# A change to a kernel

A Trainium2 kernel in Tile. Each change is traced through the code before it is run; then its result is given, and at the end why.

## The inputs

From the reference program:

~~~python
D_MODEL = 1024
BATCH = 1
SEQ = 512
DEPTH = 2
HEAD_DIM = 64
N_TOK_HEADS = 12
N_KV_HEADS = 3
GQA_GROUP = N_TOK_HEADS // N_KV_HEADS
N_MEM_HEADS = 4
N_MEM = 256
Q_W = N_TOK_HEADS * HEAD_DIM
KV_W = N_KV_HEADS * HEAD_DIM
QM_W = N_MEM_HEADS * HEAD_DIM
IN_W = Q_W + 2 * KV_W + QM_W
MIX_WIDTH = Q_W + QM_W
D_FF = -(-8 * D_MODEL // (3 * 256)) * 256
N_MIXERS = 3
BLOCK = 128
A_RADIUS = 128
C_GROUPS = ((128, 1), (512, 4), (2048, 16))
ROPE_THETA = 500000.0
ROPE_DIMS = HEAD_DIM // 4
AXIAL_THETA = 10000.0
GRID_W = 64
EPS = 1e-6
N_A = (DEPTH + 2) // N_MIXERS
N_B = (DEPTH + 1) // N_MIXERS
ATTN_SCALE = HEAD_DIM ** -0.5
kernel_name = 'hybrid_interleaved_window_axial_dilated_encoder'
_drawn_inputs = setup_inputs
def setup_inputs(seed: int = 0) -> dict:
    key = jax.random.key(seed)
    ks = jax.random.split(key, 14)
    nrm = jax.random.normal
    f32 = jnp.float32
    return {
        'x': nrm(ks[0], (BATCH, SEQ, D_MODEL), f32),
        'mem': nrm(ks[1], (BATCH, N_MEM, D_MODEL), f32),
        'mem_norm_g': 1.0 + 0.02 * nrm(ks[2], (D_MODEL,), f32),
        'w_in': nrm(ks[3], (DEPTH, D_MODEL, IN_W), f32) * D_MODEL ** -0.5,
        'w_mem_kv': nrm(ks[4], (DEPTH, D_MODEL, 2 * QM_W), f32) * D_MODEL ** -0.5,
        'w_o': nrm(ks[5], (DEPTH, MIX_WIDTH, D_MODEL), f32) * MIX_WIDTH ** -0.5,
        'g_mix_pre': 1.0 + 0.02 * nrm(ks[6], (DEPTH, D_MODEL), f32),
        'g_mix_post': 1.0 + 0.02 * nrm(ks[7], (DEPTH, D_MODEL), f32),
        'attn_sink': 0.5 * nrm(ks[8], (N_A, N_TOK_HEADS), f32),
        'qk_norm_g': 1.0 + 0.02 * nrm(ks[9], (N_B, 2, HEAD_DIM), f32),
        'w_gate_up': nrm(ks[10], (DEPTH, D_MODEL, 2 * D_FF), f32) * D_MODEL ** -0.5,
        'w_down': nrm(ks[11], (DEPTH, D_FF, D_MODEL), f32) * D_FF ** -0.5,
        'g_ffn_pre': 1.0 + 0.02 * nrm(ks[12], (DEPTH, D_MODEL), f32),
        'g_ffn_post': 1.0 + 0.02 * nrm(ks[13], (DEPTH, D_MODEL), f32),
    }
def setup_inputs(seed=0):
    import zlib
    import numpy as np
    out = dict(_drawn_inputs(seed))
    spreads = {}
    factors = {'mem_norm_g': 4.064,
     'attn_sink': 64.0,
     'qk_norm_g': 8.0,
     'g_ffn_pre': 2.764,
     'g_ffn_post': 3.769}
    for name, (base, spread) in spreads.items():
        noise = np.random.default_rng([zlib.crc32(name.encode()), seed]).standard_normal(out[name].shape)
        drawn = base * np.exp(spread * noise) if base else spread * noise
        out[name] = __import__('jax').numpy.asarray(drawn.astype(out[name].dtype))
    for name, factor in factors.items():
        out[name] = (out[name] * factor).astype(out[name].dtype)
    return out
~~~

## The kernel

This version passes the check below.

~~~python
from contextlib import ExitStack
import numpy as np
import concourse.bass as bass
from concourse import mybir
F32 = mybir.dt.float32
F32R = mybir.dt.float32r
AF = mybir.ActivationFunctionType
OP = mybir.AluOpType
AX = mybir.AxisListType
P = 128
S = 512
NT = S // P
D = 1024
KD = D // P
DEPTH = 2
NH = 12
NG = 3
NMH = 4
HD = 64
NMEM = 256
DFF = 2816
NF = DFF // P
EPS = 1e-6
NPART = 2
BIG = 1e37
PACE = [dict(lag=1.75, vlag=0.514, jstep=0.2, kstep=0.5, klag=0.9, qoff=0.0, qlag=0.55, late=2.1),
        dict(lag=1.75, vlag=0.52, jstep=0.21, kstep=0.322, klag=1.386, qoff=0.0, qlag=0.868, late=1.541)]
def _unit_layout(w, k0, nk, c0, nc_):
    v = w[k0 * P:(k0 + nk) * P, c0:c0 + nc_].reshape(nk, P, nc_)
    return v.transpose(1, 0, 2).reshape(P, nk * nc_)
def _pack(w_in, w_mem_kv, w_o, w_gate_up, w_down):
    wkv = np.empty((DEPTH, 4, P, 768), np.float32)
    wq = np.empty((DEPTH, 4, 2, P, 1024), np.float32)
    wm = np.empty((DEPTH, 4, P, 1024), np.float32)
    wo = np.empty((DEPTH, 2, KD // 2, P, 1024), np.float32)
    wgu = np.empty((DEPTH, NF, 2, P, 1024), np.float32)
    wd = np.empty((DEPTH, 2, NF // 2, P, 1024), np.float32)
    for l in range(DEPTH):
        for u in range(4):
            wkv[l, u] = _unit_layout(w_in[l], 2 * u, 2, 768, 384)
            wm[l, u] = _unit_layout(w_mem_kv[l], 2 * u, 2, 0, 512)
        for c in range(4):
            c0 = 256 * c if c < 3 else 1152
            for u in range(2):
                wq[l, c, u] = _unit_layout(w_in[l], 4 * u, 4, c0, 256)
        for h in range(2):
            for u in range(KD // 2):
                wo[l, h, u] = _unit_layout(w_o[l], 2 * u, 2, 512 * h, 512)
            for u in range(NF // 2):
                wd[l, h, u] = _unit_layout(w_down[l], 2 * u, 2, 512 * h, 512)
        for f in range(NF):
            for b in range(2):
                wgu[l, f, b] = _unit_layout(w_gate_up[l], 0, KD, b * DFF + f * P, P)
    return dict(wkv=wkv, wq=wq, wm=wm, wo=wo, wgu=wgu, wd=wd)
def _tables():
    ident = np.eye(P, dtype=np.float32)
    r = np.arange(P)[:, None]
    c = np.arange(P)[None, :]
    mask = np.zeros((P, 3 * P), np.float32)
    mask[:, :P] = np.where(c >= r, 0.0, BIG)
    mask[:, 2 * P:] = np.where(c <= r, 0.0, BIG)
    def tab(pos, n, theta):
        e = (np.arange(0, n, 2, dtype=np.float32) / np.float32(n)).astype(np.float64)
        inv = (np.float64(theta) ** -e).astype(np.float32)
        ang = (pos.astype(np.float32)[:, None] * inv[None, :]).astype(np.float64)
        return np.cos(ang).astype(np.float32), np.sin(ang).astype(np.float32)
    pos = np.arange(S)
    ca, sa = tab(pos, 16, 500000.0)
    cr, sr = tab(pos // 64, 32, 10000.0)
    cc, sc = tab(pos % 64, 32, 10000.0)
    ta = np.stack([np.concatenate([ca, ca], 1), np.concatenate([-sa, sa], 1)])
    tb = np.stack([np.concatenate([cr, cr, cc, cc], 1), np.concatenate([-sr, sr, -sc, sc], 1)])
    ta = ta.reshape(2, NT, P, 16).transpose(2, 0, 1, 3).reshape(P, -1)
    tb = tb.reshape(2, NT, P, 64).transpose(2, 0, 1, 3).reshape(P, -1)
    return dict(ident=ident, mask=mask, ropea=np.ascontiguousarray(ta), ropeb=np.ascontiguousarray(tb))
def _rows(ap, n):
    return bass.AP(tensor=ap.tensor, offset=ap.offset, ap=[[0, P], [1, n]])
class Trunk:
    def __init__(self, tc, a):
        self.tc, self.nc, self.a = tc, tc.nc, a
    def pool(self, stack, name, side="left", **kw):
        return stack.enter_context(self.tc.tile_pool(name=name, bufs=1, side=side, reuse_waits="tile", **kw))
    def psum(self, stack, name):
        return stack.enter_context(self.tc.tile_pool(name=name, bufs=1, space=bass.MemoryType.PSUM,
                                                      reuse_waits="tile"))
    def unit(self, src, dst=None, put=None, x=0, pool=None):
        nc, n = self.nc, src.shape[-1]
        def load():
            raw = self.wraw.tile([P, 1024], F32, tag="raw", name="raw", bufs=3)
            hi, lo = [(pool or self.whl).tile([P, 1024], F32R, tag=z, name=f"w{z}", bufs=4) for z in ("hi", "lo")]
            nc.sync.dma_start(raw[:, :n], src)
            return raw, hi, lo
        def part(t, c0, c1):
            raw, hi, lo = t
            self.split(hi[:, c0:c1], lo[:, c0:c1], raw[:, c0:c1])
        if put is None:
            t = load()
            part(t, 0, n)
            return t[1:]
        box = []
        def first():
            box.append(load())
            dst.append(box[0][1:])
            part(box[0], 0, n // NPART)
        put(x, first)
        for z in range(1, NPART):
            put(x + z / 4, lambda z=z: part(box[0], z * n // NPART, (z + 1) * n // NPART))
    def mm3(self, out, lh, ll, rh, rl, first, last):
        mm = self.nc.tensor.matmul
        mm(out, lh, rh, start=first, stop=False)
        mm(out, lh, rl, start=False, stop=False)
        mm(out, ll, rh, start=False, stop=last)
    def split(self, hi, lo, src):
        self.nc.scalar.activation(hi, src, AF.Copy)
        self.nc.vector.tensor_sub(lo, src, hi.bitcast(F32))
    def split_scaled(self, hi, lo, src, r):
        self.nc.scalar.activation(hi, src, AF.Copy, scale=r)
        self.nc.vector.scalar_tensor_tensor(lo, src, r, hi.bitcast(F32), op0=OP.mult, op1=OP.subtract)
    def rstd(self, r, ss, n):
        g = self.nc.gpsimd
        g.tensor_scalar(r, ss, 1.0 / n, EPS, op0=OP.mult, op1=OP.add)
        g.tensor_tensor(r, r, self.mhalf[:, :r.shape[1]], op=OP.pow)
    def squares(self, x, ss, scratch):
        self.nc.scalar.activation(scratch, x, AF.Square, accum_out=ss)
    def norm_pool(self, stack):
        self.npool = self.pool(stack, "norm", side="right")
    def gain(self, src, tag):
        g = self.npool.tile([P, D], F32, tag=tag, name="gain", bufs=1)
        self.nc.sync.dma_start(g, _rows(src, D))
        return g
    def pre_norm(self, xt, g, his, los, t, scratch, nq=4, rs=None):
        nc = self.nc
        h = self.hbuf.tile([P, D], F32, tag="h", name="h", bufs=1)
        ss = self.small.tile([P, 1], F32, tag="ss", name="ss", bufs=4)
        r = rs[:, t:t + 1] if rs is not None else self.small.tile([P, 1], F32, tag="r", name="r", bufs=4)
        self.squares(xt, ss, scratch)
        self.rstd(r, ss, D)
        if rs is not None:
            nc.vector.tensor_mul(h, xt, g)
        else:
            nc.vector.scalar_tensor_tensor(h, xt, r, g, op0=OP.mult, op1=OP.mult)
        def turn():
            for b in range(2):
                tp = self.tps.tile([P, 4, P], F32, tag="t", name="tp", bufs=2)
                for k in range(4):
                    nc.tensor.transpose(tp[:, k], h[:, (4 * b + k) * P:(4 * b + k + 1) * P], self.ident)
                k0 = 4 * b
                sl = (slice(None), slice(k0 % nq, k0 % nq + 4), slice(t * P, (t + 1) * P))
                self.split(his[k0 // nq][sl], los[k0 // nq][sl], tp)
        return turn
    def scale_rows(self, rs):
        self.rs = rs
        self.rq = self.small.tile([P, NT], F32, tag="rq", name="rq", bufs=2)
        self.nc.gpsimd.tensor_scalar(self.rq, rs, -(HD ** -0.5), 1.0, op0=OP.mult, op1=OP.mult)
    def new_rs(self):
        return self.small.tile([P, NT], F32, tag="rs", name="rs", bufs=3)
    def new_hT(self):
        self.hT = [[self.hp.tile([P, 4, S], F32R, tag=f"h{q}{z}", name="hT", bufs=1) for q in range(2)]
                   for z in range(2)]
        return self.hT
    def hslice(self, z, k, c0, c1):
        return self.hT[z][k // 4][:, k % 4, c0:c1]
    def mk_tiles(self, pool):
        return dict(a=pool.tile([P, NMH, NMEM], F32R, name="kma", tag="kma"),
                    b=pool.tile([P, NMH, NMEM], F32R, name="kmb", tag="kmb"),
                    v=pool.tile([P, 2, NMH, P], F32R, name="vm", tag="vm"))
    def mem_kv(self, l, mk, mT, rs, stage):
        w = []
        def prod(m, st):
            if not w:
                w.extend(self.unit(self.a["wm"][l, u]) for u in range(4))
            ps = self.aps.tile([P, 512], F32, tag="acc", name="ps", bufs=2)
            for k in range(KD):
                ms = (slice(None), k, slice(m * P, (m + 1) * P))
                c = slice((k % 2) * 512, (k % 2) * 512 + 512)
                self.mm3(ps, mT[0][ms], mT[1][ms], w[k // 2][0][:, c], w[k // 2][1][:, c], k == 0, k == KD - 1)
            kv = ps.rearrange("p (z h d) -> p z h d", z=2, d=HD)
            st["k2"] = stage.tile([P, 4, P], F32R, tag="q2", name="k2", bufs=2)
            r = rs[:, m:m + 1]
            self.split_scaled(st["k2"][:, :, :HD], st["k2"][:, :, HD:], kv[:, 0], r)
            self.split_scaled(mk["v"][:, m, :, :HD], mk["v"][:, m, :, HD:], kv[:, 1], r)
        out = []
        for m in range(2):
            st = {}
            out += [lambda m=m, st=st: prod(m, st),
                    lambda m=m, st=st: self.keys(st["k2"], mk["a"], mk["b"], m, 4)]
        return out
    def keys(self, k2, ka, kb, t, n):
        nc = self.nc
        tp = self.tps.tile([P, 4, P], F32, tag="t", name="tp", bufs=2)
        for h in range(n):
            nc.tensor.transpose(tp[:, h], k2[:, h].bitcast(F32), self.ident)
        c = slice(t * P, (t + 1) * P)
        nc.scalar.activation(ka[:, :, c], tp[:, :n], AF.Copy)
        nc.vector.tensor_copy(kb[:HD, :, c], tp[HD:, :n])
        nc.vector.tensor_copy(kb[HD:, :, c], tp[:HD, :n])
    def rope_a(self, x, t, n):
        v = self.nc.vector
        tmp = self.core.tile([P, 4, 16], F32, tag="rt", name="rt", bufs=2)
        cs, sn = self.ropet[:, 0, t], self.ropet[:, 1, t]
        v.tensor_mul(tmp[:, :n, 0:8], x[:, :n, 8:16], sn[:, None, 0:8].to_broadcast([P, n, 8]))
        v.tensor_mul(tmp[:, :n, 8:16], x[:, :n, 0:8], sn[:, None, 8:16].to_broadcast([P, n, 8]))
        v.tensor_mul(x[:, :n, 0:16], x[:, :n, 0:16], cs[:, None, :].to_broadcast([P, n, 16]))
        v.tensor_add(x[:, :n, 0:16], x[:, :n, 0:16], tmp[:, :n])
    def rope_b(self, x, t, n, z):
        nc = self.nc
        v = nc.vector
        tmp = self.core.tile([P, 4, HD], F32, tag="rt", name="rt", bufs=2)
        ss = self.small.tile([P, 4], F32, tag="ss4", name="ss4", bufs=2)
        nc.scalar.activation(tmp[:, :n], x[:, :n], AF.Square)
        v.tensor_reduce(ss[:, :n], tmp[:, :n], axis=AX.X, op=OP.add)
        r = self.small.tile([P, 4], F32, tag="r4", name="r4", bufs=2)
        self.rstd(r[:, :n], ss[:, :n], HD)
        v.tensor_mul(x[:, :n], x[:, :n], r[:, :n, None].to_broadcast([P, n, HD]))
        gc, gs = self.gt[:, z, 0, t], self.gt[:, z, 1, t]
        for b in range(2):
            for h in range(2):
                o = slice(32 * b + 16 * h, 32 * b + 16 * h + 16)
                i = slice(32 * b + 16 * (1 - h), 32 * b + 16 * (1 - h) + 16)
                v.tensor_mul(tmp[:, :n, o], x[:, :n, i], gs[:, None, o].to_broadcast([P, n, 16]))
        v.tensor_mul(x[:, :n], x[:, :n], gc[:, None, :].to_broadcast([P, n, HD]))
        v.tensor_add(x[:, :n], x[:, :n], tmp[:, :n])
    def rope(self, l, x, t, n, z):
        if l == 0:
            self.rope_a(x, t, n)
        else:
            self.rope_b(x, t, n, z)
    def kv_pieces(self, l):
        nc = self.nc
        self.ka = self.core.tile([P, NG, S], F32R, name="ka", tag="ka")
        self.kb = self.core.tile([P, NG, S], F32R, name="kb", tag="kb")
        self.vs = self.core.tile([P, NT, NG, P], F32R, name="vs", tag="vs")
        w = [self.unit(self.a["wkv"][l, u]) for u in range(4)]
        def prod(t, st, u):
            if u == 0:
                st["ps"] = self.aps.tile([P, 512], F32, tag="acc", name="ps", bufs=2)
            ps = st["ps"]
            for k in (2 * u, 2 * u + 1):
                c = slice((k % 2) * 384, (k % 2) * 384 + 384)
                self.mm3(ps[:, :384], self.hslice(0, k, t * P, t * P + P), self.hslice(1, k, t * P, t * P + P),
                         w[u][0][:, c], w[u][1][:, c], k == 0, k == KD - 1)
            if u == 3:
                kv = ps[:, :384].rearrange("p (z h d) -> p z h d", z=2, d=HD)
                r = self.rs[:, t:t + 1]
                self.split_scaled(self.vs[:, t, :, :HD], self.vs[:, t, :, HD:], kv[:, 1], r)
                kx = self.core.tile([P, 4, HD], F32, tag="qx", name="kx", bufs=3)
                nc.scalar.activation(kx[:, :NG], kv[:, 0], AF.Copy, scale=r)
                self.rope(l, kx, t, NG, 1)
                st["k2"] = self.core.tile([P, 4, P], F32R, tag="q2", name="k2", bufs=3)
                self.split(st["k2"][:, :NG, :HD], st["k2"][:, :NG, HD:], kx[:, :NG])
        out = []
        for t in range(NT):
            st = {}
            out.append(([lambda t=t, st=st, u=u: prod(t, st, u) for u in range(4)],
                        lambda t=t, st=st: self.keys(st["k2"], self.ka, self.kb, t, NG)))
        return out
    def q_pieces(self, l, c, qTs, put, x0):
        nc = self.nc
        w = []
        for z in range(2):
            self.unit(self.a["wq"][l, c, z], w, put, x0 - 1.5 + z / 2)
        def prod(t, st, u):
            if c not in qTs:
                qTs[c] = self.core.tile([P, 4, S], F32R, tag="qT", name="qT", bufs=2)
            if u == 0:
                st["ps"] = self.aps.tile([P, 512], F32, tag="acc", name="ps", bufs=2)
            ps = st["ps"]
            for k in (2 * u, 2 * u + 1):
                cs = slice((k % 4) * 256, (k % 4) * 256 + 256)
                self.mm3(ps[:, :256], self.hslice(0, k, t * P, t * P + P), self.hslice(1, k, t * P, t * P + P),
                         w[k // 4][0][:, cs], w[k // 4][1][:, cs], k == 0, k == KD - 1)
            if u == 3:
                qx = self.core.tile([P, 4, HD], F32, tag="qx", name="qx", bufs=3)
                q = ps[:, :256].rearrange("p (h d) -> p h d", d=HD)
                if l == 1 and c < 3:
                    nc.scalar.activation(qx, q, AF.Copy, scale=self.rs[:, t:t + 1])
                else:
                    nc.scalar.activation(qx, q, AF.Copy, scale=self.rq[:, t:t + 1])
                if c < 3:
                    self.rope(l, qx, t, 4, 0)
                st["q2"] = self.core.tile([P, 4, P], F32R, tag="q2", name="q2", bufs=3)
                self.split(st["q2"][:, :, :HD], st["q2"][:, :, HD:], qx)
        def stage(t, st):
            if c:
                tp = self.aps.tile([P, 4, P], F32, tag="acc", name="tp", bufs=2)
            else:
                tp = self.tps.tile([P, 4, P], F32, tag="t", name="tp", bufs=2)
            for h in range(4):
                nc.tensor.transpose(tp[:, h], st["q2"][:, h].bitcast(F32), self.ident)
            nc.scalar.activation(qTs[c][:, :, t * P:(t + 1) * P], tp, AF.Copy)
        out = []
        for t in range(NT):
            st = {}
            out.append(([lambda t=t, st=st, u=u: prod(t, st, u) for u in range(4)],
                        lambda t=t, st=st: stage(t, st)))
        return out
    def score(self, hd, i):
        nc = self.nc
        nk, sink = hd["nk"], hd["sink"]
        if i == 0:
            hd["rng"] = [(max(0, z - 1), min(NT, z + 2)) if sink is not None else (0, nk) for z in range(NT)]
            hd["nm"] = self.small.tile([P, 4], F32, tag="nm", name="nm", bufs=4)
            hd["den"] = self.small.tile([P, 4], F32, tag="den", name="den", bufs=4)
            hd["p"] = []
        nm, den = hd["nm"], hd["den"]
        k0, k1 = hd["rng"][i]
        n = (k1 - k0) * P
        s = self.aps.tile([P, 512], F32, tag="s", name="s", bufs=3)
        qi = hd["q"]()[:, i * P:(i + 1) * P]
        nc.tensor.matmul(s[:, :n], qi, hd["ka"][:, k0 * P:k1 * P], start=True, stop=False)
        nc.tensor.matmul(s[:, :n], qi, hd["kb"][:, k0 * P:k1 * P], start=False, stop=True)
        w = 3 * P if sink is not None else nk * P
        p = self.core.tile([P, w], F32, tag=f"p{nk}", name="p", bufs=self.pbufs[nk])
        src = s
        if sink is not None:
            off = (k0 - i + 1) * P
            nc.vector.tensor_tensor_reduce(p[:, :n], s[:, :n], self.mask[:, off:off + n], scale=1.0,
                                           scalar=self.nsink[:, sink:sink + 1], op0=OP.add, op1=OP.min,
                                           accum_out=nm[:, i:i + 1])
            src = p
        else:
            nc.vector.tensor_reduce(nm[:, i:i + 1], s[:, :n], axis=AX.X, op=OP.min)
        nc.scalar.activation(p[:, :n], src[:, :n], AF.Exp, bias=nm[:, i:i + 1], scale=-1.0,
                             accum_out=den[:, i:i + 1])
        hd["p"].append(p)
        if i < NT - 1:
            return
        rd = self.small.tile([P, 4], F32, tag="rd", name="rd", bufs=4)
        if sink is not None:
            es = self.small.tile([P, 4], F32, tag="es", name="es", bufs=3)
            nc.scalar.activation(es, nm, AF.Exp, bias=self.sink[:, sink:sink + 1], scale=1.0)
            nc.vector.tensor_add(den, den, es)
        nc.vector.reciprocal(rd, den)
        for z, (k0, k1) in enumerate(hd["rng"]):
            n = (k1 - k0) * P
            self.pooled = nc.gpsimd.tensor_scalar(hd["p"][z][:, :n], hd["p"][z][:, :n], rd[:, z:z + 1], 1.0,
                                                  op0=OP.mult, op1=OP.mult)
    def turn(self, hd, j):
        nc = self.nc
        qs = [i for i in range(NT) if hd["rng"][i][0] <= j < hd["rng"][i][1]]
        m = len(qs)
        tp = self.tps.tile([P, 4, P], F32, tag="t", name="tp", bufs=2)
        for z, i in enumerate(qs):
            jj = j - hd["rng"][i][0]
            nc.tensor.transpose(tp[:, z], hd["p"][i][:, jj * P:(jj + 1) * P], self.ident)
        th = self.core.tile([P, 4, P], F32R, tag="th", name="th", bufs=4)
        tl = self.core.tile([P, 4, P], F32R, tag="tl", name="tl", bufs=4)
        self.split(th[:, :m], tl[:, :m], tp[:, :m])
        hd[j] = (qs[0] * P, (qs[-1] + 1) * P, th[:, :m].rearrange("p a b -> p (a b)"),
                 tl[:, :m].rearrange("p a b -> p (a b)"))
    def value(self, hd, j):
        nc = self.nc
        if j == 0:
            hd["o"] = self.aps.tile([P, S], F32, tag="pv", name="o", bufs=1)
        o, hg = hd["o"], hd["hg"]
        c0, c1, th, tl = hd[j]
        last = j == hd["nk"] - 1
        nc.tensor.matmul(o[:, c0:c1], hd["v"][j], th, start=(j == 0), stop=False, skip_group_check=True)
        nc.tensor.matmul(o[:, c0:c1], hd["v"][j], tl, start=False, stop=last, skip_group_check=True)
        if not last:
            return
        odd = hg % 2
        here = slice(HD, P) if odd else slice(0, HD)
        there = slice(0, HD) if odd else slice(HD, P)
        tmp = self.core.tile([P, S], F32, tag="tmp", name="tmp", bufs=2)
        nc.scalar.activation(tmp[here], o[there], AF.Copy)
        nc.vector.tensor_add(self.tok[here, hg // 2], o[here], tmp[here])
    def consts(self, glob, tmp):
        nc, a = self.nc, self.a
        self.ropet = glob.tile([P, 2, NT, 16], F32, name="ropet")
        nc.gpsimd.dma_start(self.ropet.rearrange("p a t d -> p (a t d)"), a["ropea"])
        self.sink = glob.tile([P, NH], F32, name="sink")
        self.nsink = glob.tile([P, NH], F32, name="nsink")
        nc.gpsimd.dma_start(self.sink, _rows(a["attn_sink"], NH))
        nc.gpsimd.tensor_scalar(self.nsink, self.sink, -1.0, 1.0, op0=OP.mult, op1=OP.mult)
        rt = tmp.tile([P, 2, NT, HD], F32, name="ropeb")
        nc.gpsimd.dma_start(rt.rearrange("p a t d -> p (a t d)"), a["ropeb"])
        g = tmp.tile([P, 2, HD], F32, name="qkg")
        nc.gpsimd.dma_start(g.rearrange("p z d -> p (z d)"), _rows(a["qk_norm_g"], 2 * HD))
        nc.gpsimd.tensor_scalar(g[:, 0], g[:, 0], -(HD ** -0.5), 1.0, op0=OP.mult, op1=OP.mult)
        self.gt = glob.tile([P, 2, 2, NT, HD], F32, name="gt")
        for z in range(2):
            nc.gpsimd.tensor_mul(self.gt[:, z, 0], rt[:, 0], g[:, z, None, :].to_broadcast([P, NT, HD]))
            for b in range(2):
                for h in range(2):
                    o = slice(32 * b + 16 * h, 32 * b + 16 * h + 16)
                    i = slice(32 * b + 16 * (1 - h), 32 * b + 16 * (1 - h) + 16)
                    nc.gpsimd.tensor_mul(self.gt[:, z, 1, :, o], rt[:, 1, :, o],
                                         g[:, z, None, i].to_broadcast([P, NT, 16]))
    def mixer(self, l, mk, late):
        nc = self.nc
        pc = PACE[l]
        if l == 0:
            self.mask = self.core.tile([P, 3 * P], F32, name="mask", tag="mask")
            nc.gpsimd.dma_start(self.mask, self.a["mask"])
        self.pbufs = {4: 12 if l == 0 else 10, 2: 6}
        qT, items = {}, []
        def put(x, f):
            items.append((x, len(items), f))
        def lay(tiles, x0, dx, lag):
            for t, (prods, last) in enumerate(tiles):
                for u, f in enumerate(prods):
                    put(x0 + (t + u / len(prods)) * dx, f)
                put(x0 + (t + 1) * dx + lag, last)
        def heads():
            for hg in range(NH + NMH):
                c, h = divmod(hg, 4)
                hd = dict(hg=hg, q=lambda c=c, h=h: qT[c][:, h], sink=hg if l == 0 and c < 3 else None)
                if c < 3:
                    hd.update(nk=NT, ka=self.ka[:, c], kb=self.kb[:, c], v=[self.vs[:, j, c] for j in range(NT)])
                else:
                    hd.update(nk=2, ka=mk["a"][:, h], kb=mk["b"][:, h], v=[mk["v"][:, j, h] for j in range(2)])
                for i in range(NT):
                    put(hg + i / 4, lambda hd=hd, i=i: self.score(hd, i))
                for j in range(hd["nk"]):
                    x = hg + pc["lag"] + j * (pc["jstep"] if c < 3 else 2 * pc["jstep"])
                    put(x, lambda hd=hd, j=j: self.turn(hd, j))
                    put(x + pc["vlag"], lambda hd=hd, j=j: self.value(hd, j))
        if True:
            def reload():
                with self.tc.issue_after(self.pooled.ins):
                    for z in "abv":
                        nc.gpsimd.dma_start(mk[z], self.spill[z])
            for z, f in enumerate(late):
                put(-8 * pc["kstep"] - 1 + (pc["late"] + z) * pc["kstep"], f)
            lay(self.kv_pieces(l), -8 * pc["kstep"] - 1, pc["kstep"], pc["klag"])
            lay(self.q_pieces(l, 0, qT, put, -4 * pc["kstep"] - 1), -4 * pc["kstep"] - 1, pc["kstep"], pc["klag"])
            for c in range(1, 4):
                x0 = 4 * c - 5 + pc["qoff"]
                lay(self.q_pieces(l, c, qT, put, x0), x0, 1, pc["qlag"])
            if l:
                put(1, reload)
            heads()
            for _, _, f in sorted(items, key=lambda z: z[:2]):
                f()
    def post_norm(self, t, o, y, ss, g, gn, resid, dst, rs):
        nc = self.nc
        xt = self.npool.tile([P, D], F32, tag="x", name="xt", bufs=2)
        nc.sync.dma_start(xt, resid[t])
        r = self.small.tile([P, 1], F32, tag="ro", name="ro", bufs=4)
        nc.gpsimd.tensor_tensor(r, ss[:, 0:1], ss[:, 1:2], op=OP.add)
        self.rstd(r, r, D)
        for h in range(2):
            c = slice(512 * h, 512 * h + 512)
            nc.vector.scalar_tensor_tensor(y[:, c], o[h], r, g[:, c], op0=OP.mult, op1=OP.mult)
        nc.vector.tensor_add(y, y, xt)
        nc.sync.dma_start(dst[t], y)
        if gn is not None:
            return self.pre_norm(y, gn, self.hT[0], self.hT[1], t, xt, rs=rs)
    def new_y(self):
        return self.npool.tile([P, D], F32, tag="y", name="y", bufs=2)
    def prod(self, ps, get, nk, k, t, wu):
        c = slice((k % 2) * 512, (k % 2) * 512 + 512)
        self.mm3(ps, get(0, k, t), get(1, k, t), wu[0][:, c], wu[1][:, c], k == 0, k == nk - 1)
    def mix_out(self, get, w, wpool, gpost, gpre, resid, dst):
        g, gn = self.gain(gpost, "gpost"), self.gain(gpre, "gpre")
        wu = [[self.unit(w[h, u], pool=wpool if h else None) for u in range(4)] for h in range(2)]
        self.new_hT()
        late = []
        for t in range(NT):
            ps = [self.mps.tile([P, 512], F32, tag="mm", name="ps", bufs=6) for _ in range(2)]
            ss = self.small.tile([P, 2], F32, tag="ss2", name="ss2", bufs=4)
            y = self.new_y()
            for h in range(2):
                for k in range(KD):
                    self.prod(ps[h], get, KD, k, t, wu[h][k // 2])
                self.squares(ps[h], ss[:, h:h + 1], y[:, 512 * h:512 * h + 512])
            late.append(self.post_norm(t, ps, y, ss, g, gn, resid, dst, None))
            if t:
                late.pop(0)()
        return late
    def ffn_out(self, get, w, gpost, gpre, resid, dst, rs):
        nc = self.nc
        g = self.gain(gpost, "gpost")
        gn = self.gain(gpre, "gpre") if gpre is not None else None
        o0 = [self.npool.tile([P, 512], F32, tag=f"o{t}", name="o0", bufs=1) for t in range(NT)]
        ss = self.small.tile([P, NT, 2], F32, tag="sso", name="sso", bufs=2)
        nu = NF // 2
        for h in range(2):
            ps = [self.mps.tile([P, 512], F32, tag="mm", name="ps", bufs=6) for _ in range(NT)]
            tail = nu - 4 if h else nu
            for u in range(tail):
                wu = self.unit(w[h, u])
                for t in range(NT):
                    for k in (2 * u, 2 * u + 1):
                        self.prod(ps[t], get, NF, k, t, wu)
            if h == 0:
                for t in range(NT):
                    nc.vector.tensor_copy(o0[t], ps[t])
                    self.squares(ps[t], ss[:, t, 0:1], self.new_y()[:, :512])
        wu = [self.unit(w[1, u]) for u in range(tail, nu)]
        if gn is not None:
            self.new_hT()
        late = []
        for t in range(NT):
            for k in range(2 * tail, NF):
                self.prod(ps[t], get, NF, k, t, wu[k // 2 - tail])
            y = self.new_y()
            self.squares(ps[t], ss[:, t, 1:2], y[:, 512:])
            late.append(self.post_norm(t, [o0[t], ps[t]], y, ss[:, t], g, gn, resid, dst, rs))
            if gn is not None and t:
                late.pop(0)()
        if rs is not None:
            self.scale_rows(rs)
        return late
    def ffn(self, l, fpool, late):
        nc = self.nc
        F = [[fpool.tile([P, 2, S], F32R, tag=f"f{q}{z}", name="f", bufs=1) for q in range(NF // 2)]
             for z in range(2)]
        w = {}
        def gate_up(f, c0, c1, pg):
            for b in range(2):
                for k in range(KD):
                    s = slice(k * P, (k + 1) * P)
                    self.mm3(pg[b][:, c0:c1], w[f][b][0][:, s], w[f][b][1][:, s], self.hslice(0, k, c0, c1),
                             self.hslice(1, k, c0, c1), k == 0, k == KD - 1)
        def act(f, c0, c1, pg):
            sl = self.npool.tile([P, D], F32, tag="y", name="sl", bufs=2)
            nc.scalar.activation(sl[:, c0:c1], pg[0][:, c0:c1], AF.Silu)
            nc.vector.tensor_mul(sl[:, c0:c1], sl[:, c0:c1], pg[1][:, c0:c1])
            self.split(F[0][f // 2][:, f % 2, c0:c1], F[1][f // 2][:, f % 2, c0:c1], sl[:, c0:c1])
        def banks():
            return [self.mps.tile([P, 512], F32, tag="mm", name="pg", bufs=6) for _ in range(2)]
        def units(f):
            w[f] = [self.unit(self.a["wgu"][l, f, b]) for b in range(2)]
        pgs = []
        for f in range(2):
            units(f)
            pgs.append(banks())
            gate_up(f, 0, 256, pgs[f])
        for z in late:
            z()
        for f in range(2):
            gate_up(f, 256, 512, pgs[f])
            act(f, 0, 512, pgs[f])
        for f in range(2, NF):
            units(f)
            pg = banks()
            gate_up(f, 0, 512, pg)
            act(f, 0, 512, pg)
        return lambda z, k, t: F[z][k // 2][:, k % 2, t * P:(t + 1) * P]
    def start(self, mk, tokp):
        nc, a = self.nc, self.a
        with ExitStack() as st:
            tmp = self.pool(st, "memtmp")
            mT = [tmp.tile([P, KD, NMEM], F32R, name=f"mT{z}") for z in range(2)]
            mk1 = self.mk_tiles(tmp)
            gm = self.gain(a["mem_norm_g"], "gpost")
            g0 = self.gain(a["g_mix_pre"][0], "gpre")
            rm, rs = self.new_rs(), self.new_rs()
            for m in range(2):
                xt = self.npool.tile([P, D], F32, tag="x", name="xt", bufs=2)
                nc.sync.dma_start(xt, a["mem"][0, m * P:(m + 1) * P])
                self.pre_norm(xt, gm, [mT[0]], [mT[1]], m, tmp.tile([P, D], F32, tag="scr", name="scr", bufs=2), nq=KD, rs=rm)()
            self.new_hT()
            steps = self.mem_kv(0, mk, mT, rm, tmp) + self.mem_kv(1, mk1, mT, rm, tmp)
            xs = []
            for t in range(NT):
                steps[2 * t]()
                xt = self.npool.tile([P, D], F32, tag="y", name="xt", bufs=2)
                nc.sync.dma_start(xt, a["x"][0, t * P:(t + 1) * P])
                xs.append(self.pre_norm(xt, g0, self.hT[0], self.hT[1], t, tmp.tile([P, D], F32, tag="scr", name="scr", bufs=2), rs=rs))
                if t:
                    steps[2 * t - 1]()
                    xs.pop(0)()
            self.scale_rows(rs)
            steps[-1]()
            self.consts(self.glob, tmp)
            for z in "abv":
                nc.gpsimd.dma_start(self.spill[z], mk1[z])
        return xs
    def run(self):
        tc, nc, a = self.tc, self.nc, self.a
        with ExitStack() as top:
            top.enter_context(tc.manual_schedule(engines={mybir.EngineType.PE}))
            glob = self.glob = self.pool(top, "glob")
            self.small = self.pool(top, "small")
            self.wraw = self.pool(top, "wraw")
            self.whl = self.pool(top, "whl")
            self.hp = self.pool(top, "hT")
            self.hbuf = self.pool(top, "h")
            self.tps = self.psum(top, "tps")
            dram = top.enter_context(tc.tile_pool(name="dram", bufs=1, space=bass.MemoryType.DRAM))
            xs = [[dram.tile([P, D], F32, name=f"x{i}{t}", tag=f"x{i}{t}") for t in range(NT)] for i in range(3)]
            self.spill = dict(a=dram.tile([P, NMH, NMEM], F32R, name="ska", tag="ska"),
                              b=dram.tile([P, NMH, NMEM], F32R, name="skb", tag="skb"),
                              v=dram.tile([P, 2, NMH, P], F32R, name="svm", tag="svm"))
            x0 = [a["x"][0, t * P:(t + 1) * P] for t in range(NT)]
            out = [a["out"][0, t * P:(t + 1) * P] for t in range(NT)]
            self.ident = glob.tile([P, P], F32, name="ident")
            nc.sync.dma_start(self.ident, a["ident"])
            self.mhalf = glob.tile([P, 4], F32, name="mhalf")
            nc.gpsimd.memset(self.mhalf, -0.5)
            norm = ExitStack()
            self.norm_pool(norm)
            late = []
            for l in range(DEPTH):
                mix = ExitStack()
                tokp = self.pool(mix, f"tok{l}")
                core = ExitStack()
                self.aps = self.psum(core, f"aps{l}")
                mkp = self.pool(core, f"mk{l}")
                mk = self.mk_tiles(mkp)
                if l == 0:
                    late = self.start(mk, tokp)
                norm.close()
                self.core = self.pool(core, f"core{l}")
                self.tok = tokp.tile([P, KD, S], F32, name="tok")
                self.mixer(l, mk, late)
                core.close()
                norm = ExitStack()
                self.norm_pool(norm)
                post = ExitStack()
                self.mps = self.psum(post, f"mps{l}")
                thp = self.pool(mix, f"tokhl{l}")
                tok = [[thp.tile([P, S], F32R, name=f"tok{k}{z}") for k in range(KD)] for z in range(2)]
                for k in range(KD):
                    self.split(tok[0][k], tok[1][k], self.tok[:, k])
                wop = self.pool(mix, f"wo{l}")
                late = self.mix_out(lambda z, k, t: tok[z][k][:, t * P:(t + 1) * P], a["wo"][l], wop,
                                    a["g_mix_post"][l], a["g_ffn_pre"][l], x0 if l == 0 else xs[1], xs[2 * l])
                mix.close()
                ff = ExitStack()
                fpool = self.pool(ff, f"f{l}")
                get = self.ffn(l, fpool, late)
                last = l == DEPTH - 1
                late = self.ffn_out(get, a["wd"][l], a["g_ffn_post"][l], None if last else a["g_mix_pre"][l + 1],
                                    xs[2 * l], out if last else xs[1], None if last else self.new_rs())
                ff.close()
                post.close()
            norm.close()
def kernel(x, mem, mem_norm_g, w_in, w_mem_kv, w_o, g_mix_pre, g_mix_post, attn_sink,
           qk_norm_g, w_gate_up, w_down, g_ffn_pre, g_ffn_post):
    import concourse.bacc as _bacc
    import concourse.tile as _tile
    from concourse.bass_utils import run_bass_kernel_spmd as _run
    arr = lambda v: np.ascontiguousarray(np.asarray(v))
    ins = dict(x=x, mem=mem, mem_norm_g=mem_norm_g, g_mix_pre=g_mix_pre, g_mix_post=g_mix_post,
               attn_sink=attn_sink, qk_norm_g=qk_norm_g, g_ffn_pre=g_ffn_pre, g_ffn_post=g_ffn_post)
    ins = {k: arr(v) for k, v in ins.items()}
    ins.update(_pack(*[arr(v) for v in (w_in, w_mem_kv, w_o, w_gate_up, w_down)]))
    ins.update(_tables())
    nc = _bacc.Bacc("TRN2", target_bir_lowering=False, num_devices=1)
    arrays, aps = {}, {}
    for name, v in ins.items():
        arrays[f"in_{name}_dram"] = v
        aps[name] = nc.dram_tensor(f"in_{name}_dram", v.shape, mybir.dt.from_np(v.dtype), kind="ExternalInput").ap()
    aps["out"] = nc.dram_tensor("out_0_dram", (1, S, D), F32, kind="ExternalOutput").ap()
    with _tile.TileContext(nc) as tc:
        Trunk(tc, aps).run()
    r = _run(nc, [arrays], core_ids=[0])
    return r.results[0]["out_0_dram"]
~~~

## The check

Each version is built for the chip and then run in the instruction-level simulator with its race detector on. The run must end, and the outputs must be finite and agree with the reference within bounds. A version can fail by a data race, a semaphore race, a deadlock, NaN or inf, wrong values, a read of memory that it has not written, or a refusal by the build. The simulator fills memory that was never written with NaN and refuses most reads of bytes that still belong to an earlier tile. Tile gives a tile its slot at its first write; tiles of one tag take their slots in the order in which the code first writes them, while other ready work may be reordered; a deadlock over slots is found when the kernel is built.

## Change 1, to the kernel above

~~~diff
--- before.py
+++ after.py
@@ -23,8 +23,8 @@
 EPS = 1e-6
 NPART = 2
 BIG = 1e37
-PACE = [dict(lag=1.75, vlag=0.514, jstep=0.2, kstep=0.5, klag=0.9, qoff=0.0, qlag=0.55, late=2.1),
-        dict(lag=1.75, vlag=0.52, jstep=0.21, kstep=0.322, klag=1.386, qoff=0.0, qlag=0.868, late=1.541)]
+PACE = [dict(lag=2.0, vlag=0.514, jstep=0.2, kstep=0.5, klag=0.9, qoff=0.0, qlag=.9, late=2.1),
+ dict(lag=2.0, vlag=0.52, jstep=0.2, kstep=0.322, klag=1.386, qoff=0.0, qlag=.9, late=1.541)]
 def _unit_layout(w, k0, nk, c0, nc_):
     v = w[k0 * P:(k0 + nk) * P, c0:c0 + nc_].reshape(nk, P, nc_)
     return v.transpose(1, 0, 2).reshape(P, nk * nc_)
~~~

### Trace

1. The diff has one hunk. In `PACE[0]`, `lag` goes 1.75→2.0 and `qlag` 0.55→0.9. In `PACE[1]`, `lag` goes 1.75→2.0, `jstep` 0.21→0.2 and `qlag` 0.868→0.9. No shape, index or pool size changes. What moves is the place of `turn`, `value` and the q `stage` calls in the sorted `items` list, which sets the order of code that touches tags `p4`, `p2`, `s`, `t`, `th`, `tl`, `pv`, `acc`, `qT` and `q2`.

2. How binding is that order? `tc.manual_schedule(engines={mybir.EngineType.PE})` keeps TensorE's instructions in written order. The other engines may be reordered, but tiles of one tag are first written in code order. A cycle closes when a PE instruction waits, itself or through another engine's instruction, for a slot whose release depends on a later PE instruction.

3. `qlag` 0.9, tag `q2`, 3 bufs. The last product of tile t is at x0+t+0.75 and its stage at x0+t+1.9. At that stage tiles t and t+1 have been written; tile t+2 is written only at x0+t+2.75. At most two of the tiles of each of chunks 1 to 3 are live, within three slots. For c=1, x0 = -1, so the last stage is at 3.9, before the first score of head 4 at 4.0. For c=3 it is at 11.9, before 12.0. The q readiness question closes there.

4. `p4` in layer 0, 12 bufs. Head hg+3 starts writing at hg+3. Head hg's last turn is at hg+2.0+3·0.2 = hg+2.6. The slots of three heads suffice.

5. `p4` in layer 1, 10 bufs. Head hg+2, i=2, at hg+2.5, needs a slot of head hg, released only after the last turn at hg+2.6, since every turn reads all four p tiles. The order is inverted here. Does PE stall? The blocked instruction is the `Exp` on ScalarE, which makes the first write to `p`. The score matmuls themselves need only an `s` slot. The next score is at hg+2.75, after the turn at 2.6, so only one `s` tile is held up and PE reaches the turn. No cycle follows from this place.

6. `p2`, 6 bufs, memory heads 12 to 15, in both layers (`self.pbufs = {4: 12 if l == 0 else 10, 2: 6}`). Here `sink` is None, so `p` is first written by `nc.scalar.activation(p[:, :n], src[:, :n], AF.Exp, ...)`, which reads `s`. `nk` is 2, and the step between turns is `2 * pc["jstep"]` = 0.4. Head 12's turns are now at 14.0 and 14.4; both read all four p tiles, because `rng` is (0, 2) for every i.

7. Tiles by hand. Head 12 takes p2 tiles 0–3 at 12.0–12.75. Head 13 takes tiles 4 and 5 at 13.0 and 13.25, and the six slots are full. Tile 6 (13.5) needs a slot of head 12, none of which is free until `turn(12, 1)` at 14.4. Head 13's own tiles are freed still later, at 15.4. So the `Exp` of tile 6 waits, and those of tiles 7 (13.75) and 8 (14.0) behind it.

8. Meanwhile PE issues the score matmuls. `s = self.aps.tile([P, 512], F32, tag="s", name="s", bufs=3)`: the scores at 13.5, 13.75 and 14.0 take the three `s` slots, each held until its `Exp` has read it. The score of head 14, i=1, at 14.25 needs a fourth. It comes before `turn(12, 1)` at 14.4 in PE order.

9. Does anything release an `s` slot earlier? The `tensor_reduce` for the minimum is not the last reader; `src = s` in the `Exp` is. So the score at 14.25 waits for `Exp` 6, that waits for `turn(12, 1)`, and that stands behind the score on PE. The cycle is closed.

10. The old numbers as a cross-check: the second turn was at 12+1.75+0.4 = 14.15 in layer 0 (14.17 in layer 1), after the score at 14.0 and before 14.25. Exactly three `s` tiles were held and PE got to the turn. The 0.25 added to `lag` takes that margin away.

11. Other tags: `th`/`tl` have 4 bufs, and `value` follows its turn by 0.514 (0.52 in layer 1) at spacing 0.2, so at most three are live. `pv`: in layer 0 a token head's last value at hg+3.114 precedes the next head's first at hg+3.514 (hg+3.12 and hg+3.52 in layer 1). These hold.

12. The cycle in step 9 depends on fixed PE order and slot counts, first in layer 0, and not on timing. The forecast is a deadlock over slots, found when the kernel is built.

Verdict before the run: it deadlocks (chance of passing: 4 in 100).

### Result

The version deadlocked.

~~~text
DeadlockException: Deadlock detected!
Tile raw_2661 (needed by I-2664, InstDMACopy from kernel.py::91) is waiting for a slot of tag 'raw' (without tag= or offset=, a tile's tag is its name) of pool 'wraw' (bufs=3); all of that tag's slots are held by raw_2643, raw_2649, raw_2655.
Tile p_2366 (needed by I-2368, InstActivation from kernel.py::323) is waiting for a slot of tag 'p2' of pool 'core0' (bufs=6); all of that tag's slots are held by p_2259, p_2278, p_2292, p_2310, p_2333, p_2352.
Tile s_2417 (needed by I-2418, InstMatmult from kernel.py::310) is waiting for a slot of tag 's' (without tag= or offset=, a tile's tag is its name) of pool 'aps0' (bufs=3); all of that tag's slots are held by s_2363, s_2381, s_2406.
If the tiles on a line above must be live at the same time, raise bufs= for their tag or give some of them another tag.
  line 649, in kernel: with _tile.TileContext(nc) as tc:
~~~

## Trying a fix

Steps 7 to 9 found it: p_2366 is tile 6, all six p2 slots are held, and s_2417 is the score at 14.25 facing s_2363, s_2381, s_2406. The turn at 14.4 must precede 14.25; dropping the doubled step keeps lag 2.0 and takes no space.

~~~diff
--- before.py
+++ after.py
@@ -414,5 +414,5 @@
                     put(hg + i / 4, lambda hd=hd, i=i: self.score(hd, i))
                 for j in range(hd["nk"]):
-                    x = hg + pc["lag"] + j * (pc["jstep"] if c < 3 else 2 * pc["jstep"])
+                    x = hg + pc["lag"] + j * pc["jstep"]
                     put(x, lambda hd=hd, j=j: self.turn(hd, j))
                     put(x + pc["vlag"], lambda hd=hd, j=j: self.value(hd, j))
~~~

In both layers head 12's second turn moves to 14.2, behind the third held score at 14.0 and ahead of 14.25; heads 13 and 14 repeat this. Values at 14.514 and 14.714 stay within four th/tl slots and one pv slot. No tile grows. The remaining risk is layer 1's p4 with 10 slots, where one score waits across the turn at hg+2.6, and splits that must pass a waiting Exp on ScalarE. Chance of passing: 88 in 100.

The patched version passed the check.

The patched version passed, with `lag=2.0`, `jstep=0.2` and `qlag=.9` kept; it was not run on a chip. The patch cures the fault for the check by moving each memory head's second turn. It gives up half the gap between that head's two turns, 0.4 to 0.2, leaving 0.05 before the score at 14.25. Three details of the try need correcting. Head 13 repeats head 12's pattern, but head 14 does not: when its turns come, only the `Exp`s of the scores at 15.5 and 15.75 wait for its slots, and no score follows 15.75. In layer 1 `vlag` is 0.52, so head 12's values stand at 14.52 and 14.72. In layer 1's `p4` case it is the `Exp` that waits across the turn, holding one `s` slot, and not the score matmul. A larger `2:` count in `self.pbufs` is another place, untested, and its space is not shown.

## Why change 1 failed

PE order is manual, so a score must not stand before a turn if all three `s` slots are held and can be freed only by `Exp`s that wait for that turn. The limits come from `bufs=self.pbufs[nk]` with `2: 6` and `bufs=3` for tag `s`: together they let PE issue no score after the one at 14.0 until head 12's second turn has run. In the first kernel the second turn stood at 14.15 and 14.17 in the two layers, ahead of the score at 14.25.

On a chip. The build stops while the instructions are being ordered, so no program exists and nothing reaches a chip.

The trace in hindsight. The trace's forecast was right. Steps 7 to 9 decided it, and the pools `core0` and `aps0` in the message confirm "first in layer 0" in step 12.

The `raw` line was not foreseen, and it is not needed for the cycle; it is likely a consequence, but its chain is not printed. Step 5's conclusion that `p4` in layer 1 closes no cycle could not be tested by the failing build. The patched version keeps the token heads' last turn at hg+2.6, after the score at hg+2.5, and passes, which bears step 5 out. No second fault showed.

To carry over. When a change shifts the offsets that order work on a manually scheduled PE, list for each tag the tiles written before the releasing instruction. Check the slots of the tag feeding it as well: here six `p2` slots plus three `s` slots allowed scores only up to 14.0 before the second turn.
